# Two-layer hybrid block: sparse and differential attention, state-space path, feed-forward network

A Trainium2 kernel in Tile, and a series of changes to it. Each change is traced through the code, then its result is given.

`kernel_body` runs `first`, `second` and `ffn` over 256 tokens of width 2048, with transposed activations kept as a float32r high part and low part. `gemm` streams weight blocks by DMA into `w32`, splits them into `wh` and `wl` on the scalar and vector engines, and `mm3` issues three matmuls per call into `acc` banks, which an `evac` function reads at the end. Attention, compression and state-space work is written as Python generators; `wunit` calls `step` after each half unit, and `step` spends credit to emit the next pieces of the generator at the head of `queue`. `drain` runs generators to their end. Tiles come from tagged rings such as `ev`, `bv`, `pT` and `pS`, and semaphores generated from the tile accesses order the engines.

## The inputs

The reference program's inputs, by name, type and shape:

~~~text
x: float32 [1, 256, 2048]
c: float32 [1, 2048]
positions: int32 [1, 256]
w_ada: float32 [1, 2048, 6144]
b_ada: float32 [1, 6144]
g_pre: float32 [1, 2048]
g_post: float32 [1, 2048]
w_in: float32 [1, 2048, 11824]
pe_ck: float32 [1, 32, 64]
pe_cv: float32 [1, 32, 64]
w_ck1: float32 [1, 2048, 256]
w_ck2: float32 [1, 256, 64]
w_cv1: float32 [1, 2048, 256]
w_cv2: float32 [1, 256, 64]
w_br_a: float32 [1, 1024, 2048]
w_br_b: float32 [1, 1024, 2048]
w_out: float32 [1, 2048, 2048]
norm1_w_2: float32 [1, 2048]
w_in_2: float32 [1, 2048, 8192]
lam_re_2: float32 [1, 64, 64]
lam_im_2: float32 [1, 64, 64]
log_step_2: float32 [1, 64]
ssm_b_re_2: float32 [1, 64, 64, 16]
ssm_b_im_2: float32 [1, 64, 64, 16]
ssm_c_re_2: float32 [1, 64, 16, 64]
ssm_c_im_2: float32 [1, 64, 16, 64]
ssm_d_2: float32 [1, 1024]
w_glu_2: float32 [1, 1024, 1024]
b_glu_2: float32 [1, 1024]
q_norm_w_2: float32 [1, 64]
k_norm_w_2: float32 [1, 64]
lambda_q1_2: float32 [1, 64]
lambda_k1_2: float32 [1, 64]
lambda_q2_2: float32 [1, 64]
lambda_k2_2: float32 [1, 64]
subln_w_2: float32 [1, 128]
w_proj_ssm_2: float32 [1, 1024, 2048]
w_proj_attn_2: float32 [1, 1024, 2048]
w_out_2: float32 [1, 2048, 2048]
rel_bias_2: float32 [32, 8]
norm2_w_2: float32 [1, 2048]
w_ffn_gate_2: float32 [1, 2048, 5632]
w_ffn_up_2: float32 [1, 2048, 5632]
w_ffn_down_2: float32 [1, 5632, 2048]
~~~

## The kernel

This version passes the check below. Parts that the changes do not touch are left out, as marked.

~~~python
import math
from contextlib import ExitStack
import numpy as np
import concourse.bass as bass
import concourse.tile as tile
from concourse import mybir
from concourse._compat import with_exitstack
F = mybir.dt.float32
R = mybir.dt.float32r
BF = mybir.dt.bfloat16
I32 = mybir.dt.int32
AF = mybir.ActivationFunctionType
ALU = mybir.AluOpType
AX = mybir.AxisListType
P = 128
S = 256
D = 2048
NEG = -1e30
TWO_PI = 2.0 * math.pi
MAGIC = 12582912.0
GELU_C = math.sqrt(2.0 / math.pi)
SUB, ADD, MUL, MAX = ALU.subtract, ALU.add, ALU.mult, ALU.max
def _pi_parts():
    parts, rest = [], np.longdouble("6.283185307179586476925286766559005768")
    for bits in (8, 9, 10):
        e = math.floor(math.log2(float(rest)))
        q = np.longdouble(2.0) ** (e - bits + 1)
        c = np.floor(rest / q) * q
        parts.append(float(c))
        rest = rest - c
    parts.append(float(np.float32(rest)))
    return parts
PI_PARTS = _pi_parts()
class K:
    def __init__(self, ctx, tc, a, out, dbg=None):
        self.tc, self.nc, self.a, self.out, self.dbg = tc, tc.nc, a, out, dbg
        self.queue, self.credit = [], 0.0
        ec = ctx.enter_context
        self.cst = ec(tc.tile_pool(name="cst", bufs=1))
        self.wp = ec(tc.tile_pool(name="wp", bufs=1))
        self.io = ec(tc.tile_pool(name="io", bufs=1))
        self.sm = ec(tc.tile_pool(name="sm", bufs=4))
        self.ps = ec(tc.tile_pool(name="ps", bufs=1, space=bass.MemoryType.PSUM))
        self.dr = ec(tc.tile_pool(name="dr", bufs=1, space=bass.MemoryType.DRAM))
    def step(self):
        if self.queue:
            self.credit += self.queue[0][1]
        while self.queue and self.credit > 0:
            try:
                self.credit -= next(self.queue[0][0])
            except StopIteration:
                self.queue.pop(0)
        if not self.queue:
            self.credit = 0.0
    def drain(self, keep=0):
        while len(self.queue) > keep:
            for _ in self.queue.pop(0)[0]:
                pass
        self.credit = min(self.credit, 0.0)
    def later(self, gen, rate, at=None):
        self.queue.insert(len(self.queue) if at is None else at, (gen, rate))
    def d(self, name, ap):
        if self.dbg is not None and name in self.dbg:
            self.nc.sync.dma_start(self.dbg[name], ap)
    def acc(self):
        return self.ps.tile([P, 512], F, tag="acc", name="acc", bufs=4)
    def pS(self):
        return self.ps.tile([P, 512], F, tag="pS", name="pS", bufs=2)
    def pT(self):
        return self.ps.tile([P, 512], F, tag="pT", name="pT", bufs=2)
    def ev(self, shape=(P, 512), dtype=F):
        return self.io.tile(list(shape), dtype, tag="ev", name="ev", bufs=3)
    def bv(self, shape=(P, 512), dtype=F):
        return self.io.tile(list(shape), dtype, tag="bv", name="bv", bufs=3)
    def small(self, n, name="small", shape=None):
        return self.sm.tile(shape or [P, n], F, tag=f"sm{n}", name=name, bufs=6)
    def split(self, n=2):
        wh = self.wp.tile([P, 2, 512], R, tag="wh", name="wh", bufs=3)
        wl = self.wp.tile([P, 2, 512], R, tag="wl", name="wl", bufs=3)
        return wh, wl
    def w32(self):
        return self.wp.tile([P, 4, 512], F, tag="w32", name="w32", bufs=3)
    def mm3(self, acc, xh, xl, wh, wl, start, stop):
        mm = self.nc.tensor.matmul
        mm(acc, xh, wh, start=start, stop=False)
        mm(acc, xh, wl, start=False, stop=False)
        mm(acc, xl, wh, start=False, stop=stop)
    def wunit(self, w, g, u):
        nc = self.nc
        w32 = self.w32()
        nc.sync.dma_start(w32, w[g, u])
        for h in range(2):
            wh, wl = self.split()
            src = w32[:, 2 * h:2 * h + 2, :]
            nc.scalar.copy(wh, src)
            nc.vector.tensor_tensor(wl, src, wh.bitcast(F), op=SUB)
            for kk in range(2):
                yield 4 * u + 2 * h + kk, wh[:, kk, :], wl[:, kk, :]
            self.step()
    def gemm(self, x, w, g, evac, units=None, k0=0, bank=None):
        xh, xl = x
        units = units if units is not None else range(w.shape[1])
        bank = bank or self.acc
        accs = [bank(), bank()]
        last = 4 * units[-1] + 3
        first = 4 * units[0]
        for u in units:
            for k, wh, wl in self.wunit(w, g, u):
                for t in range(2):
                    c = slice(t * P, t * P + P)
                    self.mm3(accs[t], xh[:, k - k0, c], xl[:, k - k0, c], wh, wl, k == first, k == last)
        for t in range(2):
            evac(t, accs[t])
# ... lines 114 to 129 left out
    def transpose(self, dst, src, rows=P):
        self.nc.tensor.transpose(dst, src, self.ident[:rows, :rows])
    def t4(self, src):
        p = self.pT()
        for i in range(4):
            self.transpose(p[:, i * P:i * P + P], src[:, i * P:i * P + P])
        return p
    def hilo(self, h, l, src, scale=1.0):
        nc = self.nc
        if scale == 1.0:
            nc.scalar.copy(h, src)
            nc.vector.tensor_tensor(l, src, h.bitcast(F), op=SUB)
        else:
            nc.scalar.activation(h, src, AF.Copy, scale=scale)
            nc.vector.scalar_tensor_tensor(l, src, scale, h.bitcast(F), op0=MUL, op1=SUB)
    def rsqrt(self, out, ss, n, eps):
        w = ss.shape[-1]
        m = self.small(w, "ms", list(ss.shape))
        self.nc.vector.tensor_scalar(m, ss, 1.0 / n, eps, op0=MUL, op1=ADD)
        self.nc.gpsimd.tensor_tensor(out, m, self.mhalf[:, :w], op=ALU.pow)
    def sincos(self, sin, cos, ang, shape):
        nc, sm = self.nc, self.sm
        k = sm.tile(shape, F, tag="sck", name="sck", bufs=1)
        r = sm.tile(shape, F, tag="scr", name="scr", bufs=1)
# ... lines 154 to 165 left out
    def rope(self, x, cc, ss, half):
        nc = self.nc
        sh = list(x.shape)
        n = sh[1]
        t = self.sm.tile([P, n, 2 * half], F, tag="ropet", name="ropet", bufs=2)
        u = self.sm.tile([P, n, 2 * half], F, tag="ropeu", name="ropeu", bufs=2)
        b = [P, n, 2 * half]
        h = [P, n, half]
        nc.vector.tensor_tensor(t, x[:, :, :2 * half], cc.to_broadcast(b), op=MUL)
        nc.vector.tensor_tensor(u[:, :, :half], x[:, :, half:2 * half], ss[:, :, :half].to_broadcast(h), op=MUL)
        nc.vector.tensor_tensor(u[:, :, half:], x[:, :, :half], ss[:, :, half:].to_broadcast(h), op=MUL)
        nc.vector.tensor_tensor(x[:, :, :2 * half], t, u, op=ADD)
    def rope_tables(self, ang, n, half, name):
        nc = self.nc
        sn = self.sm.tile([P, n, half], F, tag=name + "sn", name="sn", bufs=1)
        cc = self.cst.tile([P, n, 2 * half], F, name=name + "cc")
        ss = self.cst.tile([P, n, 2 * half], F, name=name + "ss")
        self.sincos(sn, cc[:, :, :half], ang, [P, n, half])
        nc.vector.tensor_copy(cc[:, :, half:], cc[:, :, :half])
        nc.vector.tensor_scalar(ss[:, :, :half], sn, -1.0, None, op0=MUL)
        nc.vector.tensor_copy(ss[:, :, half:], sn)
        return cc, ss
    def consts(self):
# ... lines 189 to 193 left out
        self.ident = c.tile([P, P], F, name="ident")
        ld(self.ident, a["c_ident"])
        self.ccol = c.tile([P, 16], F, name="ccol")
        ld(self.ccol, a["c_cols"])
        self.vec = c.tile([P, 6, 16], F, name="vec")
        ld(self.vec, a["vecs"])
        self.ones = c.tile([P, P], F, name="ones")
        nc.vector.memset(self.ones, 1.0)
        self.mhalf = c.tile([P, 16], F, name="mhalf")
        nc.vector.memset(self.mhalf, -0.5)
    def tables(self, m):
        nc, a, c = self.nc, self.a, self.cst
        ld = nc.scalar.dma_start
        posi = c.tile([P, 3], I32, name="posi")
        ld(posi, a["pos"])
        inv = c.tile([P, 24], F, name="inv")
        ld(inv, a["c_inv"])
        cm = c.tile([P, 2, 2, 32], F, name="cmask")
        ld(cm, a["c_cmp"])
        self.cmask = cm
        rm = c.tile([P, 10], F, name="rmask")
        ld(rm, a["c_rows"])
        self.rmask = rm
        self.pe = c.tile([P, 2, 16], F, name="pe")
        ld(self.pe, a["pe"])
        self.identb = c.tile([P, P], BF, name="identb")
# ... lines 220 to 222 left out
        self.cnt = m.tile([P, S], F, name="cnt")
        nc.scalar.dma_start(self.cnt, a["c_cnt"])
        self.maska = m.tile([P, 2, P], BF, name="maska")
        nc.vector.tensor_copy(self.maska[:, 0, :], mb[:, :P])
        nc.vector.tensor_copy(self.maska[:, 1, :], mb[:, :P])
        self.maskb = m.tile([P, S], BF, name="maskb")
        nc.vector.tensor_copy(self.maskb, mb[:, P:384])
        posf = c.tile([P, 3], F, name="posf")
        nc.vector.tensor_copy(posf, posi)
        anga = c.tile([P, 3, 8], F, name="anga")
        angb = c.tile([P, 2, 16], F, name="angb")
# ... lines 234 to 239 left out
    def first(self):
        with ExitStack() as ctx:
            self._first(ctx)
    def _first(self, ctx):
        tc, nc, a = self.tc, self.nc, self.a
        m = ctx.enter_context(tc.tile_pool(name="b1", bufs=1))
        H = self.io.tile([P, 16, S], R, tag="H", name="hH")
        L = self.io.tile([P, 16, S], R, tag="L", name="hL")
        x = (H, L)
        crow = m.tile([1, D], F, tag="S9", name="crow")
        nc.sync.dma_start(crow, a["c_row"])
        ab = m.tile([P, 2, 4, 512], F, tag="S23", name="ab")
        ab = [ab[:, 0], ab[:, 1], m.tile([P, 4, 512], F, tag="S6", name="ab2")]
        nc.sync.dma_start(ab[0], a["w_ada_ss"][0, 0])
        xT = m.tile([P, 16, S], F, tag="S8", name="xT")
        for i in range(4):
            nc.sync.dma_start(xT[:, 4 * i:4 * i + 4, :], a["xT"][:, 4 * i:4 * i + 4, :])
        cb = m.tile([P, 4, 512], F, tag="S0", name="cb")
# ... lines 258 to 261 left out
        sq = m.tile([P, 2, 4, S], F, tag="S1", name="sq")
# ... lines 263 to 279 left out
        rb = m.tile([P, S], F, name="rbc")
        nc.scalar.copy(rb, prb[:, :S])
        b1 = self.cst.tile([P, 16], F, name="b1")
        nc.vector.tensor_scalar(b1, self.vec[:, 1, :], 1.0, None, op0=ADD)
        accs = [self.acc() for _ in range(4)] + [self.pS() for _ in range(2)]
        gs = m.tile([P, 16, 2], F, name="gs")
        parts = {}
        for tag, pool, gg in (("S1", m, (0, 1)), ("X", self.io, (2, 3)), ("S9", m, (4, 5))):
            pt = pool.tile([P, 2, 2, 512], F, tag=tag, name="part" + tag)
# ... lines 289 to 306 left out
        for j in range(16):
            for s in range(2):
# ... lines 309 to 312 left out
                for q in range(2):
                    e = m.tile([P, 2, 512], F, tag="junk", name="junk")
# ... lines 315 to 343 left out
        def second_half(g, evac):
            def ev(t, acc):
                nc.vector.tensor_tensor(parts[g][:, t, :], acc, parts[g][:, t, :], op=ADD)
                evac(t, parts[g][:, t, :])
            self.gemm(x, a["w_in"], g, ev, units=[3])
        self.tables(m)
        kc2 = m.tile([P, 2, 4, S], F, tag="S0", name="kc2")
        qk = m.tile([P, 2, 8, S], F, tag="S23", name="qk")
        qaT = qk[:, 0]
        kT = qk[:, 1].rearrange("p (g b) s -> p g b s", b=2)
        vA = m.tile([P, 2, 2, S], F, name="vA")
# ... lines 355 to 374 left out
        def roped_T(dst, g, nh, tab, half):
            def evac(t, acc):
                e = self.ev()
                nc.scalar.copy(e, acc)
                self.rope(e.rearrange("p (h d) -> p h d", h=nh), tab[0][:, t:t + 1, :], tab[1][:, t:t + 1, :], half)
                p4 = self.t4(e)
                nc.vector.tensor_copy(dst[:, 4 * g:4 * g + 4, t * P:t * P + P], p4.rearrange("p (g q) -> p g q", g=4))
            return evac
        def ga_gates():
# ... lines 384 to 398 left out
            gaT = m.tile([48, S], F, name="gaT")
# ... lines 400 to 403 left out
            gate = m.tile([P, 2, 48], F, name="gate")
# ... lines 405 to 408 left out
        def gate_row(gacc):
            for k in range(16):
# ... lines 411 to 413 left out
                for q in range(4):
                    c = slice(q * 512, q * 512 + 512)
                    if k == 0:
                        nc.vector.tensor_scalar(gacc[:, c], wv[:, c], self.ccol[:, k:k + 1], None, op0=MUL)
                    else:
                        nc.vector.scalar_tensor_tensor(gacc[:, c], wv[:, c], self.ccol[:, k:k + 1], gacc[:, c],
                                                       op0=MUL, op1=ADD)
                    yield 0.6
            for n in range(4):
                c = slice(n * 512, n * 512 + 512)
                pg = self.pT()
                nc.tensor.matmul(pg, self.ones, gacc[:, c], start=True, stop=True)
                bg = self.bv()
                nc.sync.dma_start(bg, a["b_gate"][:, c].to_broadcast([P, 512]))
                gp = self.bv()
                nc.sync.dma_start(gp, a["g_post"][:, c].to_broadcast([P, 512]))
                nc.vector.tensor_tensor(bg, pg, bg, op=ADD)
# ... lines 431 to 435 left out
        box = {}
        self.later(self.compress(m, kc2, box), 1.0)
        def silu_T(dst, g):
            def evac(t, acc):
                th = self.ev()
                nc.scalar.activation(th, acc, AF.Tanh, scale=0.5)
                nc.vector.scalar_tensor_tensor(th, th, 1.0, acc, op0=ADD, op1=MUL)
                p4 = self.t4(th)
                nc.scalar.activation(dst[:, 4 * g:4 * g + 4, t * P:t * P + P],
                                     p4.rearrange("p (g q) -> p g q", g=4), AF.Copy, scale=0.5)
            return evac
        zaT = m.tile([P, 8, S], F, tag="S6", name="zaT")
# ... lines 448 to 450 left out
        oa = self.io.tile([P, 2, 8, S], R, tag="X", name="oa")
        self.later(self.attn_a(m, oa, qaT, kT, vA, box["kcT"], box["vV"], gate, zaT), 1.2)
        qbT = m.tile([P, 8, S], F, tag="S1", name="qbT")
        for g in range(2):
            second_half(4 + g, roped_T(qbT, g, 4, self.rb, 16))
        kbT = m.tile([P, 8, S], F, tag="S0", name="kbT")
        vB = m.tile([P, 2, 1024], F, tag="S9", name="vB")
# ... lines 458 to 462 left out
        zbT = m.tile([P, 8, S], F, tag="S6", name="zbT")
        for g in range(2):
            self.gemm(x, win, 10 + g, silu_T(zbT, g))
        ob = m.tile([P, 2, 8, S], R, tag="S23", name="ob")
        self.drain()
        self.later(self.attn_b(m, ob, qbT, kbT, vB, zbT), 1.2)
        tma = m.tile([P, 2, D], F, tag="S8", name="tma")
        for n in range(4):
# ... lines 471 to 475 left out
        gacc = m.tile([P, D], F, tag="S9", name="gacc")
        self.later(gate_row(gacc), 0.8)
        for n in range(4):
            c = slice(n * 512, n * 512 + 512)
            tb = {}
            def ev_mb(t, acc):
                tb[t] = m.tile([P, 512], F, tag="pts", name="tmb", bufs=2)
                nc.scalar.activation(tb[t], acc, AF.Tanh, scale=0.5)
            def ev_a(t, acc):
                nc.vector.scalar_tensor_tensor(tma[:, t, c], tma[:, t, c], 1.0, acc, op0=ADD, op1=MUL)
            def ev_b(t, acc):
                nc.vector.scalar_tensor_tensor(tb[t], tb[t], 1.0, acc, op0=ADD, op1=MUL)
                nc.vector.tensor_tensor(tma[:, t, c], tma[:, t, c], tb[t], op=ADD)
# ... lines 489 to 492 left out
        H2 = self.io.tile([P, 16, S], R, tag="H", name="mH")
        L2 = self.io.tile([P, 16, S], R, tag="L", name="mL")
# ... lines 495 to 500 left out
        x1 = self.x1 = self.io.tile([P, 2, D], F, tag="X", name="x1")
        nc.sync.dma_start(x1, a["x"])
        og = m.tile([P, 2, D], F, tag="S8", name="og")
        ss = self.cst.tile([P, 2, 4], F, name="ss0")
        for n in range(4):
            c = slice(n * 512, n * 512 + 512)
            def ev_o(t, acc):
                j = self.ev()
                nc.scalar.activation(j, acc, AF.Square, accum_out=ss[:, t, n:n + 1])
                nc.vector.tensor_tensor(og[:, t, c], acc, gacc[:, c], op=MUL)
# ... lines 511 to 515 left out
        H3 = self.io.tile([P, 16, S], R, tag="H", name="x1H")
        L3 = self.io.tile([P, 16, S], R, tag="L", name="x1L")
        ss1 = self.cst.tile([P, 2, 4], F, name="ss1")
# ... lines 519 to 526 left out
    def norm_T(self, H, L, n, t, src, v, ss):
        nc = self.nc
        p4 = self.t4(src)
        j = self.ev()
        nc.scalar.activation(j, src, AF.Square, accum_out=ss[:, t, n:n + 1])
        e = self.ev([P, 4, P])
        sc = self.vec[:, v, 4 * n:4 * n + 4].unsqueeze(2).to_broadcast([P, 4, P])
        nc.vector.tensor_tensor(e, p4.rearrange("p (g q) -> p g q", g=4), sc, op=MUL)
        cc = slice(t * P, t * P + P)
        self.hilo(H[:, 4 * n:4 * n + 4, cc], L[:, 4 * n:4 * n + 4, cc], e)
    def norm_r(self, ss):
        nc = self.nc
        r = self.cst.tile([P, 3, 2], F, name="rn")
        s1 = self.small(2, "s1")
        nc.vector.tensor_reduce(s1, ss, axis=AX.X, op=ADD)
        self.rsqrt(r[:, 0, :], s1, D, 1e-6)
        nc.vector.tensor_scalar(r[:, 1, :], r[:, 0, :], 0.5, None, op0=MUL)
        return r
    def gelu2(self, y, tmp, shape):
        nc = self.nc
        nc.vector.tensor_tensor(tmp, y, y, op=MUL)
        nc.vector.tensor_scalar(tmp, tmp, 0.044715, 1.0, op0=MUL, op1=ADD)
        nc.vector.tensor_tensor(tmp, tmp, y, op=MUL)
        nc.scalar.activation(tmp, tmp, AF.Tanh, scale=GELU_C)
        nc.vector.scalar_tensor_tensor(y, tmp, 1.0, y, op0=ADD, op1=MUL)
    def compress(self, m, kc2, box):
        nc, a = self.nc, self.a
        blk = m.tile([P, 2, 16, 4, 16], F, tag="S1", name="blk")
# ... lines 555 to 564 left out
        w2 = m.tile([P, 2, 2, 64], F, name="wc2")
        nc.scalar.dma_start(w2, a["w_c2"])
        kcT = m.tile([P, P], F, name="kcT")
        vV = m.tile([P, 8, P], F, tag="junk", name="vV")
# ... lines 569 to 578 left out
                    nc.tensor.matmul(ph[64 * br:64 * br + 64, :S], blk[:, br, kk].rearrange("p g c -> p (g c)"),
                                     ws[br][:, k, :], start=kk == 0, stop=kk == 15)
        yield 0.5
        h = self.bv([P, S])
        tmp = self.bv([P, S])
        nc.scalar.copy(h, ph[:, :S])
        self.gelu2(h, tmp, [P, S])
        yield 1.5
        ph = self.pT()
        for i in range(2):
            self.transpose(ph[:, P * i:P * i + P], h[:, P * i:P * i + P])
        hT2 = self.bv([P, 2, P])
        nc.vector.tensor_copy(hT2, ph[:, :S].rearrange("p (i n) -> p i n", i=2))
        for br in range(2):
            pt = hT2[:, :, 64 * br:64 * br + 64]
            if br == 0:
                hT = m.tile([P, 2, 4, 2, 16], F, tag="hT", name="hTk")
# ... lines 596 to 602 left out
                kk = m.tile([P, 1, 64], F, name="kcr")
                nc.scalar.copy(kk[:, 0, :], pk[:, :64])
                self.rope(kk, self.ra[0][:, 2:3, :], self.ra[1][:, 2:3, :], 8)
                kb = m.tile([P, 2, 64], F, name="kcb")
# ... lines 607 to 612 left out
            else:
                hT = m.tile([P, 2, 2, 2, 4, 16], F, tag="hT", name="hTv")
# ... lines 615 to 630 left out
    def attn_a(self, m, oa, qaT, kT, vA, kcT, vV, gate, zaT):
        nc = self.nc
        pcT = m.tile([P, 2, 2, P], F, name="pcT")
        for t in range(2):
            sc = m.tile([P, 16, 16], F, tag="csc", name="csc", bufs=1)
# ... lines 636 to 646 left out
            nc.vector.tensor_reduce(mx, sc, axis=AX.X, op=MAX)
            b3 = [P, 16, 16]
            nc.vector.tensor_tensor(sc, sc, mx.unsqueeze(2).to_broadcast(b3), op=SUB)
            nc.scalar.activation(sc, sc, AF.Exp, scale=0.125)
            nc.vector.tensor_tensor(sc, sc, self.cmask[:, 1, t:t + 1, :16].to_broadcast(b3), op=MUL)
            nc.vector.tensor_reduce(mx, sc, axis=AX.X, op=ADD)
            nc.vector.tensor_scalar(mx, mx, 1.0, None, op0=MAX)
            nc.vector.reciprocal(mx, mx)
            nc.vector.tensor_tensor(mx, mx, gate[:, t, :].rearrange("p (h c) -> p h c", c=3)[:, :, 0], op=MUL)
            nc.vector.tensor_tensor(sc, sc, mx.unsqueeze(2).to_broadcast(b3), op=MUL)
            pt = self.pT()
            for hf in range(2):
# ... lines 659 to 661 left out
        for pr in range(8):
            g = pr // 2
            for t in range(2):
# ... lines 665 to 671 left out
                for h2 in range(2):
# ... lines 673 to 679 left out
                    p = m.tile([P, 2, nk], F, tag="p", name="p", bufs=2)
# ... lines 681 to 693 left out
                    pts = m.tile([P, n, P], F, tag="pts", name="pts", bufs=2)
                    nc.scalar.copy(pts, pt[:, :n * P].rearrange("p (n q) -> p n q", n=n))
                    pTs.append(pts)
                    yield 1.2 if t else 0.8
                po = self.pT()
                nc.tensor.matmul(po[:, :P], vV[:, pr, :], pcT[:, t, pr // 4, :], start=True, stop=False,
                                 skip_group_check=True)
                for b in range(2):
                    for kb in range(t + 1):
                        for h2 in range(2):
                            nc.tensor.matmul(po[64 * h2:64 * h2 + 64, :P], vA[:, kb, b, g * 64:g * 64 + 64],
                                             pTs[h2][:, b * (t + 1) + kb, :], start=False,
                                             stop=b == 1 and kb == t, skip_group_check=True)
                e = self.bv([P, P])
                nc.vector.tensor_tensor(e, po[:, :P], zaT[:, pr, qs], op=MUL)
                self.hilo(oa[:, 0, pr, qs], oa[:, 1, pr, qs], e)
                yield 0.5
    def attn_b(self, m, ob, qbT, kbT, vB, zbT):
        nc = self.nc
        sc = 128.0 ** -0.5
        for h in range(8):
            pts = m.tile([P, 3, P], F, tag="pts", name="pts", bufs=2)
            for t in range(2):
# ... lines 717 to 725 left out
                p = m.tile([P, nk], F, tag="p", name="p", bufs=2)
# ... lines 727 to 732 left out
                for i in range(t + 1):
                    self.transpose(pt[:, i * P:i * P + P], p[:, i * P:i * P + P])
                nc.scalar.copy(pts[:, 2 * t:2 * t + 1, :] if t == 0 else pts[:, 1:3, :],
                               pt[:, :nk].rearrange("p (n q) -> p n q", n=t + 1))
                yield 1.2 if t else 0.8
            po = self.pT()
            vs = slice(h * P, h * P + P)
            nc.tensor.matmul(po[:, :S], vB[:, 0, vs], pts[:, 0:2, :].rearrange("p a b -> p (a b)"),
                             start=True, stop=True)
            nc.tensor.matmul(po[:, P:S], vB[:, 1, vs], pts[:, 2, :], start=False, stop=True, skip_group_check=True)
            e = self.bv([P, S])
            nc.vector.tensor_tensor(e, po[:, :S], zbT[:, h, :], op=MUL)
            self.hilo(ob[:, 0, h, :], ob[:, 1, h, :], e)
            yield 0.8
    def second(self):
        with ExitStack() as ctx:
            self._second(ctx)
    def ssm_pre(self, m, co):
        nc, a = self.nc, self.a
        q = m.tile([P, 3, 32], F, tag="TW", name="ssmq", bufs=2)
        nc.scalar.dma_start(q, a["ssm_q"])
        bb = m.tile([P, 2, 32, 16], F, name="ssmb")
        nc.scalar.dma_start(bb.rearrange("p r i c -> p r (i c)"), a["ssm_b"])
        cm = m.tile([P, 2, 32, 16], F, name="ssmc")
        nc.scalar.dma_start(cm.rearrange("p r i c -> p r (i c)"), a["ssm_c"])
        dg = m.tile([P, 24], F, name="ssmd")
        nc.scalar.dma_start(dg, a["ssm_dk"])
        zs = [m.tile([P, 2, 4, 2, 16], F, name=f"z{i}") for i in range(1)]
        kd = [m.tile([P, 2, P], F, name=f"kd{i}") for i in range(1)]
# ... lines 762 to 765 left out
        TT = nc.vector.tensor_tensor
        nc.vector.tensor_scalar(lr, lr, -1e-4, None, op0=ALU.min)
        nc.scalar.activation(ls, ls, AF.Exp)
        w = m.tile([P, 10, 32], F, tag="TW", name="ssmw", bufs=2)
# ... lines 770 to 775 left out
        A = m.tile([P, 2, 32, 8], F, name="apow")
# ... lines 777 to 782 left out
        nc.vector.reciprocal(den, den)
        nc.vector.tensor_scalar(nr, ar, 1.0, None, op0=SUB)
        TT(fr, nr, lr, op=MUL)
        TT(t0, ai, li, op=MUL)
# ... lines 787 to 789 left out
        TT(t0, nr, li, op=MUL)
        TT(fi, fi, t0, op=SUB)
        TT(fi, fi, den, op=MUL)
        yield 2.0
        for n in (1, 2, 4):
            tr = self.bv([P, 2, 32, 4])
            b = [P, 32, n]
            br = A[:, 0, :, n - 1:n].to_broadcast(b)
            bi = A[:, 1, :, n - 1:n].to_broadcast(b)
            TT(A[:, 0, :, n:2 * n], A[:, 0, :, :n], br, op=MUL)
            TT(tr[:, 0, :, :n], A[:, 1, :, :n], bi, op=MUL)
            TT(A[:, 1, :, n:2 * n], A[:, 0, :, :n], bi, op=MUL)
            TT(tr[:, 1, :, :n], A[:, 1, :, :n], br, op=MUL)
            TT(A[:, 0, :, n:2 * n], A[:, 0, :, n:2 * n], tr[:, 0, :, :n], op=SUB)
            TT(A[:, 1, :, n:2 * n], A[:, 1, :, n:2 * n], tr[:, 1, :, :n], op=ADD)
            yield 1.0
        A8 = m.tile([P, 3, 32], F, name="apow8")
        nc.vector.tensor_copy(A8[:, 0], A[:, 0, :, 7])
        nc.vector.tensor_scalar(A8[:, 1], A[:, 1, :, 7], -1.0, None, op0=MUL)
        nc.vector.tensor_copy(A8[:, 2], A[:, 1, :, 7])
        b3 = [P, 32, 16]
        frb, fib = fr.unsqueeze(2).to_broadcast(b3), fi.unsqueeze(2).to_broadcast(b3)
        t = [self.bv(b3) for _ in range(2)]
        TT(t[0], bb[:, 0], fib, op=MUL)
        TT(t[1], bb[:, 1], fib, op=MUL)
        for r in range(2):
            TT(bb[:, r], bb[:, r], frb, op=MUL)
            TT(bb[:, r], bb[:, r], t[1 - r], op=SUB if r == 0 else ADD)
        nc.vector.tensor_scalar(cm[:, 1], cm[:, 1], -1.0, None, op0=MUL)
        co += [A, A8, bb, cm, dg, zs, kd]
        yield 4.0
    def ssm(self, m, ud, co, yT, yhl):
        nc = self.nc
        A, A8, bb, cm, dg, zs, kd = co
        TT = nc.vector.tensor_tensor
        mm = nc.tensor.matmul
        A4 = [A[:, r].rearrange("p (q e) w -> p q e w", q=4) for r in range(2)]
        B4 = [bb[:, r].rearrange("p (q e) c -> p q e c", q=4) for r in range(2)]
        C4 = [cm[:, r].rearrange("p (q e) c -> p q e c", q=4) for r in range(2)]
        U2 = m.tile([P, 8, 16, 16], F, tag="Y2", name="U2")
        src = ud.rearrange("(c l) (q n) -> q c l n", l=8, q=4)
        for q in range(4):
            nc.gpsimd.dma_start(U2[32 * q:32 * q + 32].rearrange("p l b c -> p l (b c)"), src[q])
        uE = m.tile([P, 2, 2048], F, tag="S23", name="uE")
        u3 = uE[:, 0, :].rearrange("p (b q c) -> p b q c", b=16, q=4)
        E = uE[:, 1, :].rearrange("p (c r i) -> p c r i", r=2, i=32)
        for b4 in range(4):
            p = self.pT()
            x = self.bv([P, 4, P])
            nc.scalar.copy(x.rearrange("p b (l c) -> p l b c", l=8), U2[:, ::-1, 4 * b4:4 * b4 + 4, :])
            for j in range(4):
                self.transpose(p[:, j * P:j * P + P], x[:, j, :])
# ... lines 842 to 844 left out
        for e in range(8):
            W = m.tile([P, 1152], F, tag="VW", name="W", bufs=2)[:, :1024].rearrange(
                "p (r q l c) -> p r q l c", r=2, q=4, l=8)
            sh = [P, 4, 7, 16]
            for r in range(2):
                nc.scalar.copy(W[:, r, :, 0, :], B4[r][:, :, e, :])
                x, y = self.bv([P, 512]), self.bv([P, 512])
                x, y = (v[:, :448].rearrange("p (q l c) -> p q l c", q=4, l=7) for v in (x, y))
                br, bi = (B4[s][:, :, e, :].unsqueeze(2).to_broadcast(sh) for s in (r, 1 - r))
                pr, pi = (A4[s][:, :, e, 0:7].unsqueeze(3).to_broadcast(sh) for s in (0, 1))
                TT(x, pr, br, op=MUL)
                TT(y, pi, bi, op=MUL)
                TT(W[:, r, :, 1:, :], x, y, op=SUB if r == 0 else ADD)
                yield 1.6
            WT = m.tile([P, 2, 4, P], F, tag="TW", name="WT", bufs=2)
# ... lines 860 to 876 left out
        for c in range(2, 32):
            t0 = m.tile(b2, F, tag="sc0", name="sc0", bufs=2)
            t1 = m.tile(b2, F, tag="sc1", name="sc1", bufs=2)
# ... lines 880 to 884 left out
        Y2 = m.tile([P, 8, 16, 16], F, tag="Y2", name="Y2")
        def taps(e):
            V = m.tile([P, 1152], F, tag="VW", name="V", bufs=2).rearrange("p (r q l c) -> p r q l c", r=2, q=4, l=9)
            sh = [P, 4, 8, 16]
            for r in range(2):
                nc.scalar.copy(V[:, r, :, 0, :], C4[r][:, :, e, :])
                x, y = self.bv([P, 4, 8, 16]), self.bv([P, 4, 8, 16])
                cr, ci = (C4[s][:, :, e, :].unsqueeze(2).to_broadcast(sh) for s in (r, 1 - r))
                pr, pi = (A4[s][:, :, e, :].unsqueeze(3).to_broadcast(sh) for s in (0, 1))
                TT(x, pr, cr, op=MUL)
                TT(y, pi, ci, op=MUL)
                TT(V[:, r, :, 1:, :], x, y, op=ADD if r == 0 else SUB)
                yield 1.8
            z, k = zs[0], kd[0]
# ... lines 899 to 910 left out
            kw = self.dr.tile([P, S], F, name=f"kw{e}")
            nc.gpsimd.dma_start(kw, k.rearrange("p z n -> p (z n)"))
            T = m.tile([P, 8, P], F, tag="TW", name="T", bufs=2)
# ... lines 914 to 920 left out
        def outputs(e, V, T):
            for g2 in range(2):
                h = slice(64 * g2, 64 * g2 + 64)
                p = self.pS() if g2 == 0 else self.pT()
                for q in range(4):
                    mm(p[32 * q:32 * q + 32, :P], u3[:, 2 * e + g2, q, :], T[:, 2 * q + g2, :], start=True, stop=False,
                       tile_position=(0, 32 * q))
                for r in range(2):
                    for q in range(4):
                        mm(p[32 * q:32 * q + 32, :P], E[h, :, r, 8 * q + e], V[h, r, q, 1:].rearrange("p l c -> p (l c)"),
                           start=False, stop=r == 1, tile_position=(64 * g2, 32 * q))
                nc.scalar.copy(Y2[:, :, 2 * e + g2, :], p[:, :P].rearrange("p (l c) -> p l c", l=8))
            if e % 2 == 1:
                self.gelu2(Y2[:, :, 2 * e - 2:2 * e + 2, :], self.bv([P, 8, 4, 16]), None)
                yield 2.2
        held = None
        for e in range(8):
# ... lines 938 to 942 left out
        for b in range(2):
            y = m.tile([P, 1152], F, tag="VW", name="yT", bufs=2)[:, :1024].rearrange("p (q n) -> p q n", q=4)
            yT.append(y)
            yv = y.rearrange("p q (c l) -> p l q c", l=8)
            for l in range(0, 8, 4):
                p = self.pT()
                for j in range(4):
                    self.transpose(p[:, j * P:j * P + P], Y2[:, l + j, 8 * b:8 * b + 8, :].rearrange("p b c -> p (b c)"))
                nc.scalar.copy(yv[:, l:l + 4], p.rearrange("p (l q c) -> p l q c", l=4, q=4))
            yield 0.1
        y2 = m.tile([P, 2, 8, S], R, tag="S23", name="yhl")
        yhl += [y2[:, 0], y2[:, 1]]
        for b in range(2):
            for q in range(0, 4, 2):
                k = slice(2 * q + b, 2 * q + b + 3, 2)
                self.hilo(y2[:, 0, k, :], y2[:, 1, k, :], yT[b][:, q:q + 2, :], 0.5)
                yield 0.6
    def _second(self, ctx):
        tc, nc, a = self.tc, self.nc, self.a
        m = ctx.enter_context(tc.tile_pool(name="b2", bufs=1))
        x, win, r1 = self.x, a["w_in_2"], self.r1
        x1 = self.x1
        self.xd = self.dr.tile([P, 2, D], F, name="xd")
        hb = m.tile([P, 8], F, name="hb")
        nc.scalar.dma_start(hb, a["ssm_bg"])
        nc.vector.tensor_scalar(hb, hb, 0.5, None, op0=MUL)
        ud = self.dr.tile([S, 1024], F, name="ud")
        def ev_u(g):
            def evac(t, acc):
                e = self.ev()
                nc.scalar.activation(e, acc, AF.Copy, scale=r1[:, 0, t:t + 1])
                nc.gpsimd.dma_start(ud[t * P:t * P + P, 512 * g:512 * g + 512], e)
            return evac
        co = []
        self.later(self.ssm_pre(m, co), 1.0)
        for g in range(2):
            self.gemm(x, win, g, ev_u(g))
        self.drain()
        lv = self.ev([P, 4, 64])
        nc.scalar.dma_start(lv, a["lam"].to_broadcast([P, 4, 64]))
        lp = self.ev([P, 2, 64])
        nc.vector.tensor_tensor(lp, lv[:, 0::2, :], lv[:, 1::2, :], op=MUL)
        ls = m.tile([P, 2], F, name="lams")
        nc.vector.tensor_reduce(ls, lp, axis=AX.X, op=ADD)
        nc.scalar.activation(ls, ls, AF.Exp)
        nlam = m.tile([P, 1], F, name="nlam")
        nc.vector.tensor_tensor(nlam, ls[:, 1:2], ls[:, 0:1], op=SUB)
        nc.vector.tensor_scalar(nlam, nlam, -(0.8 - 0.6), None, op0=ADD)
        qkw = m.tile([P, 3], F, name="qkw")
        nc.scalar.dma_start(qkw, a["qk_w"])
        wq = m.tile([P, 2], F, name="wq")
        nc.vector.tensor_scalar(wq[:, 0:1], qkw[:, 0:1], qkw[:, 1:2], 64.0 ** -0.5, op0=MUL, op1=MUL)
        nc.vector.tensor_scalar(wq[:, 1:2], qkw[:, 2:3], 1.0 - (0.8 - 0.6), None, op0=MUL)
        rel = m.tile([32, 8], F, name="rel")
        nc.scalar.dma_start(rel, a["rel"])
        hot = m.tile([32, 512], F, tag="S8", name="hot")
        nc.scalar.dma_start(hot, a["c_hot"])
        anti = m.tile([P, P], F, name="anti")
        nc.scalar.dma_start(anti, a["c_anti"])
        pb = self.pT()
        nc.tensor.matmul(pb[:8, :], rel, hot, start=True, stop=True)
        bv = self.ev([8, 512])
        nc.scalar.copy(bv, pb[:8, :])
        bd = self.dr.tile([8, 512], F, name="bd")
        nc.scalar.dma_start(bd, bv)
        nc.gpsimd.dma_start(self.xd, x1)
        qk = self.io.tile([P, 2, 8, S], F, tag="X", name="qk2")
        qT, kT = qk[:, 0], qk[:, 1]
        v2 = m.tile([P, 2, 1024], F, name="v2")
        def ev_qk(dst, g, w):
            def evac(t, acc):
                e = self.ev([P, 8, 64])
                ef = e.rearrange("p h d -> p (h d)")
                nc.scalar.activation(ef, acc, AF.Copy, scale=r1[:, 0, t:t + 1])
                sq = self.ev([P, 8, 64])
                nc.scalar.activation(sq.rearrange("p h d -> p (h d)"), acc, AF.Square, scale=r1[:, 0, t:t + 1])
                ss = self.small(8, "qks")
                nc.vector.tensor_reduce(ss, sq, axis=AX.X, op=ADD)
                rq = self.small(8, "qkr")
                self.rsqrt(rq, ss, 64, 1e-6)
                nc.vector.tensor_tensor(e, e, rq.unsqueeze(2).to_broadcast([P, 8, 64]), op=MUL)
                p4 = self.t4(ef)
                d = dst[:, 4 * g:4 * g + 4, t * P:t * P + P]
                pv = p4.rearrange("p (g q) -> p g q", g=4)
                if w is None:
                    nc.vector.tensor_copy(d, pv)
                else:
                    nc.scalar.activation(d, pv, AF.Copy, scale=w)
            return evac
        ya = m.tile([P, 2, 8, S], R, tag="S8", name="ya")
        yT, yhl = [], []
        self.later(self.ssm(m, ud, co, yT, yhl), 1.5)
        for g in range(2):
            self.gemm(x, win, 2 + g, ev_qk(qT, g, wq[:, 0:1]))
            self.gemm(x, win, 4 + g, ev_qk(kT, g, None))
            self.gemm(x, win, 6 + g, lambda t, acc: nc.scalar.activation(
                v2[:, t, g * 512:g * 512 + 512], acc, AF.Copy, scale=r1[:, 0, t:t + 1]))
            self.later(self.attn_d(m, g, ya, qT, kT, v2, nlam, wq, bd, anti), 1.4, at=max(len(self.queue) - 1, 0))
        tg = self.dr.tile([8, 2, P, 512], F, name="tg")
        for n in range(8):
            def ev_gate(t, acc):
                e = self.ev()
                nc.scalar.activation(e, acc, AF.Tanh, scale=r1[:, 1, t:t + 1])
                nc.gpsimd.dma_start(tg[n, t], e)
            self.gemm(x, win, 8 + n, ev_gate)
        self.drain(1)
        def gates(n):
            gt = [self.ev(), self.ev()]
            for t in range(2):
                nc.sync.dma_start(gt[t], tg[n, t])
            return gt
        m1 = self.io.tile([P, 2, D], F, tag="X", name="m1")
# ... lines 1055 to 1057 left out
            def ev_pa(t, acc):
                nc.vector.scalar_tensor_tensor(m1[:, t, c], gt[t], 1.0, acc, op0=ADD, op1=MUL)
# ... lines 1060 to 1062 left out
        y2 = m.tile([P, 2, 8, S], R, tag="S8", name="y2")
        for g in range(2):
            def ev_glu(n, acc):
                k = 4 * g + n
                e = self.ev([P, S])
                nc.scalar.activation(e, acc, AF.Tanh, scale=0.5, bias=hb[:, k:k + 1])
                nc.vector.scalar_tensor_tensor(e, e, 1.0, yT[k % 2][:, k // 2, :], op0=ADD, op1=MUL)
                self.hilo(y2[:, 0, k, :], y2[:, 1, k, :], e, 0.25)
            self.gemm_b(yhl, a["w_glu_2"], g, ev_glu)
        self.d("y2", y2.bitcast(F)[:, 0])
        H = self.io.tile([P, 16, S], R, tag="H", name="m2H")
        L = self.io.tile([P, 16, S], R, tag="L", name="m2L")
# ... lines 1075 to 1077 left out
            def ev_ps(t, acc):
                nc.vector.scalar_tensor_tensor(gt[t], gt[t], 1.0, acc, op0=ADD, op1=MUL)
                nc.vector.tensor_tensor(gt[t], gt[t], m1[:, t, c], op=ADD)
                p4 = self.t4(gt[t])
                cc = slice(t * P, t * P + P)
                self.hilo(H[:, 4 * n:4 * n + 4, cc], L[:, 4 * n:4 * n + 4, cc],
                          p4.rearrange("p (g q) -> p g q", g=4), 0.5)
            self.gemm((y2[:, 0], y2[:, 1]), a["w_proj_ssm_2"], n, ev_ps)
        H2 = self.io.tile([P, 16, S], R, tag="H", name="x2H")
        L2 = self.io.tile([P, 16, S], R, tag="L", name="x2L")
        ss = self.cst.tile([P, 2, 4], F, name="ss2")
        x1 = self.x1 = self.io.tile([P, 2, D], F, tag="X", name="x2")
# ... lines 1090 to 1092 left out
            def ev_o(t, acc):
                nc.vector.tensor_tensor(x1[:, t, c], acc, x1[:, t, c], op=ADD)
# ... lines 1095 to 1101 left out
    def attn_d(self, m, h4, ya, qT, kT, v2, nlam, wq, bd, anti):
        nc = self.nc
        if True:
            eo = [m.tile([P, 512], F, tag="eo", name="eo", bufs=2) for _ in range(2)]
            for hh in range(4):
                h = 4 * h4 + hh
                src = bd[h:h + 1, 0:1]
                tt = self.bv([P, S])
                nc.gpsimd.dma_start(tt, bass.AP(tensor=src.tensor, offset=src.offset, ap=[[1, P], [1, S]]))
                pj = self.pT()
                nc.tensor.matmul(pj[:, :S], anti, tt, start=True, stop=True)
                bias = m.tile([P, P + S], F, tag="bias", name="bias")
# ... lines 1114 to 1116 left out
                p = m.tile([P, 2, P + S], F, tag="p", name="p", bufs=2)
                sp = [self.pS(), self.pS()]
                for t in range(2):
                    for mm in range(2):
                        hp = slice(64 * mm, 64 * mm + 64)
                        o = sp[mm][:, :P] if t == 0 else sp[mm][:, P:P + S]
                        nc.tensor.matmul(o, qT[hp, h, t * P:t * P + P], kT[hp, h, :P * t + P], start=True, stop=True)
                for mm in range(2):
# ... lines 1125 to 1145 left out
                pts = m.tile([P, 3, P], F, tag="pts", name="pts", bufs=1)
# ... lines 1147 to 1157 left out
            for t in range(2):
# ... lines 1159 to 1163 left out
                nc.vector.scalar_tensor_tensor(ya[:, 1, 4 * h4:4 * h4 + 4, c], pv, wq[:, 1:2], hd.bitcast(F),
                                               op0=MUL, op1=SUB)
                yield 4.0
    def subnorm(self, o):
        nc = self.nc
        b = [P, 4, P]
        c = self.bv(b)
        big = 2.0 ** 60
        nc.vector.tensor_scalar(c, o, big, -big, op0=ALU.min, op1=MAX)
        nc.scalar.activation(c, c, AF.Square)
        s1 = self.small(4, "sn1")
        nc.vector.tensor_reduce(s1, c, axis=AX.X, op=ADD)
        d = self.bv(b)
        nc.scalar.activation(d, o, AF.Square, scale=2.0 ** -70)
        s2 = self.small(4, "sn2")
# ... lines 1179 to 1194 left out
    def ffn(self):
        with ExitStack() as ctx:
            tc, nc, a = self.tc, self.nc, self.a
            m = ctx.enter_context(tc.tile_pool(name="ff", bufs=1))
            x, r2, x2 = self.x, self.r2, self.x1
            base = 0
            for part, nf in enumerate((6, 5)):
                aT = m.tile([P, 2, 4 * nf, S], R, tag="aT", name="aT")
                for f in range(nf):
                    sg = {}
                    def ev_g(t, acc):
                        sg[t] = m.tile([P, 512], F, tag="sg", name="sg", bufs=4)
                        nc.scalar.activation(sg[t], acc, AF.Silu, scale=r2[:, 0, t:t + 1])
                    def ev_u(t, acc):
                        nc.vector.scalar_tensor_tensor(sg[t], acc, r2[:, 0, t:t + 1], sg[t], op0=MUL, op1=MUL)
                        p4 = self.t4(sg[t])
                        cc = slice(t * P, t * P + P)
                        self.hilo(aT[:, 0, 4 * f:4 * f + 4, cc], aT[:, 1, 4 * f:4 * f + 4, cc],
                                  p4.rearrange("p (g q) -> p g q", g=4))
# ... lines 1214 to 1217 left out
                    def ev_d(t, acc):
                        nc.vector.tensor_tensor(x2[:, t, c], acc, x2[:, t, c], op=ADD)
                        if part == 1:
                            nc.sync.dma_start(self.out[t, :, c], x2[:, t, c])
# ... lines 1222 to 1225 left out
def kernel_body(ctx: ExitStack, tc: tile.TileContext, a, out, dbg=None):
    k = K(ctx, tc, a, out, dbg)
    k.consts()
    k.first()
    k.second()
    k.ffn()
def _blocked(w):
    kk, n = w.shape
    return np.ascontiguousarray(w.reshape(kk // 512, 4, P, n // 512, 512).transpose(3, 0, 2, 1, 4))
def _cols(v):
    return v.reshape(-1, P).T
# ... lines 1237 to 1244 left out
    def cnt(dist):
        return np.where(dist >= 0, (dist <= 128).astype(f) + (dist % 4 == 0) + (dist % 16 == 0), 0.0).astype(f)
# ... lines 1247 to 1262 left out
def _lay(i):
# ... lines 1264 to 1295 left out
    def gp(v):
        return v.reshape((32, 2) + v.shape[1:]).reshape((32, P) + v.shape[2:])
# ... lines 1298 to 1305 left out
    o["ssm_dk"] = np.concatenate([dk, np.tile(np.eye(16, dtype=np.float32), (8, 1))], axis=1)
    o["qk_w"] = np.stack([np.tile(sq["q_norm_w_2"], 2), np.tile(sq["k_norm_w_2"], 2), sq["subln_w_2"]], axis=1)
# ... lines 1308 to 1314 left out
def kernel(**inputs):
# ... lines 1316 to 1320 left out
    for name, v in lay.items():
        arrays[f"in_{name}_dram"] = v
        args[name] = nc.dram_tensor(f"in_{name}_dram", v.shape, mybir.dt.from_np(v.dtype), kind="ExternalInput").ap()
    out = nc.dram_tensor("out_0_dram", (2, P, D), F, kind="ExternalOutput").ap()
# ... lines 1325 to 1329 left out
~~~

## The check

Each version is built for the chip and then run in the instruction-level simulator with its race detector on. The run must end, and the outputs must be finite and agree with the reference within bounds. A version can fail by a data race (a PSUM bank conflict among them), a semaphore race, a deadlock, NaN or inf, wrong values, a read of memory that it has not written, or a refusal by the build. The simulator fills memory that was never written with NaN and refuses most reads of bytes that still belong to an earlier tile. Tile gives a tile its slot at its first write; tiles of one tag take their slots in the order in which the code first writes them, while other ready work may be reordered; a deadlock over slots is found when the kernel is built.

## Change 1, to the kernel above

~~~diff
--- before.py
+++ after.py
@@ -792,7 +792,7 @@
         TT(fi, fi, den, op=MUL)
         yield 2.0
         for n in (1, 2, 4):
-            tr = self.bv([P, 2, 32, 4])
+            tr = self.ev([P, 2, 32, 4])
             b = [P, 32, n]
             br = A[:, 0, :, n - 1:n].to_broadcast(b)
             bi = A[:, 1, :, n - 1:n].to_broadcast(b)
@@ -809,12 +809,13 @@
         nc.vector.tensor_copy(A8[:, 2], A[:, 1, :, 7])
         b3 = [P, 32, 16]
         frb, fib = fr.unsqueeze(2).to_broadcast(b3), fi.unsqueeze(2).to_broadcast(b3)
-        t = [self.bv(b3) for _ in range(2)]
-        TT(t[0], bb[:, 0], fib, op=MUL)
+        t = [self.ev(b3) for _ in range(4)]
+        TT(t[0], bb[:, 0], frb, op=MUL)
         TT(t[1], bb[:, 1], fib, op=MUL)
-        for r in range(2):
-            TT(bb[:, r], bb[:, r], frb, op=MUL)
-            TT(bb[:, r], bb[:, r], t[1 - r], op=SUB if r == 0 else ADD)
+        TT(t[2], bb[:, 1], frb, op=MUL)
+        TT(t[3], bb[:, 0], fib, op=MUL)
+        TT(bb[:, 0], t[0], t[1], op=SUB)
+        TT(bb[:, 1], t[2], t[3], op=ADD)
         nc.vector.tensor_scalar(cm[:, 1], cm[:, 1], -1.0, None, op0=MUL)
         co += [A, A8, bb, cm, dg, zs, kd]
         yield 4.0
~~~

The change makes `ssm_pre` take `tr` and its product tiles from `ev` rather than `bv`, and computes four separate products in `t` before writing `bb`. Two things are to be checked: whether each of the four `t` tiles can get a slot of `ev` with `bufs=3` before its first write, and whether every product reads `bb[:, 0]` and `bb[:, 1]` before either is overwritten.

`ev` is a ring with `bufs=3`. `t = [self.ev(b3) for _ in range(4)]` names four tiles, and slots go at first writes: `TT(t[0], bb[:, 0], frb, op=MUL)`, `TT(t[1], bb[:, 1], fib, op=MUL)` and `TT(t[2], bb[:, 1], frb, op=MUL)` take three. `TT(t[3], bb[:, 0], fib, op=MUL)` is a fourth first write with no slot free. The last read of `t[0]` and `t[1]` is `TT(bb[:, 0], t[0], t[1], op=SUB)`; that of `t[2]` is `TT(bb[:, 1], t[2], t[3], op=ADD)`.

All four product lines stand above both writes of `bb`, so the values would be right. That same order closes the circle. The `SUB` line overwrites `bb[:, 0]`, which the `t[3]` line reads, so it must follow that read. The `ADD` line reads `t[3]` itself.

So `t[3]` waits for a slot, and both lines that would free one wait for `t[3]`: three slots held, four needed. Later `ev` tiles, such as `e` in `ev_u`, queue behind `t[3]`, so `acc` banks stay unread and the gemm stops as well.

Verdict: it deadlocks.

Result: the version deadlocked.

~~~text
DeadlockException: Deadlock detected!
Tile ev_7251 (needed by I-7255, InstTensorTensor from kernel.py::816) is waiting for a slot of tag 'ev' (without tag= or offset=, a tile's tag is its name) of pool 'io' (bufs=3); all of that tag's slots are held by ev_7248, ev_7249, ev_7250.
Tile acc_7440 (needed by I-7448, InstMatmult from kernel.py::85) is waiting for a slot of tag 'acc' (without tag= or offset=, a tile's tag is its name) of pool 'ps' (bufs=4); all of that tag's slots are held by acc_7038, acc_7039, acc_7265, acc_7266.
Tile w32_7792 (needed by I-7793, InstDMACopy from kernel.py::91) is waiting for a slot of tag 'w32' (without tag= or offset=, a tile's tag is its name) of pool 'wp' (bufs=3); all of that tag's slots are held by w32_7528, w32_7606, w32_7678.
[cut]
~~~

## Change 2, to the kernel above

This one passes the check and is taken as given; some later changes start from it.

~~~diff
--- before.py
+++ after.py
@@ -1031,7 +1031,7 @@
             return evac
         ya = m.tile([P, 2, 8, S], R, tag="S8", name="ya")
         yT, yhl = [], []
-        self.later(self.ssm(m, ud, co, yT, yhl), 1.5)
+        self.later(self.ssm(m, ud, co, yT, yhl), 1.2)
         for g in range(2):
             self.gemm(x, win, 2 + g, ev_qk(qT, g, wq[:, 0:1]))
             self.gemm(x, win, 4 + g, ev_qk(kT, g, None))
~~~

## Change 3, on top of change 2

~~~diff
--- before.py
+++ after.py
@@ -888,7 +888,7 @@
             sh = [P, 4, 8, 16]
             for r in range(2):
                 nc.scalar.copy(V[:, r, :, 0, :], C4[r][:, :, e, :])
-                x, y = self.bv([P, 4, 8, 16]), self.bv([P, 4, 8, 16])
+                x, y = self.ev([P, 4, 8, 16]), self.ev([P, 4, 8, 16])
                 cr, ci = (C4[s][:, :, e, :].unsqueeze(2).to_broadcast(sh) for s in (r, 1 - r))
                 pr, pi = (A4[s][:, :, e, :].unsqueeze(3).to_broadcast(sh) for s in (0, 1))
                 TT(x, pr, cr, op=MUL)
@@ -931,7 +931,7 @@
                            start=False, stop=r == 1, tile_position=(64 * g2, 32 * q))
                 nc.scalar.copy(Y2[:, :, 2 * e + g2, :], p[:, :P].rearrange("p (l c) -> p l c", l=8))
             if e % 2 == 1:
-                self.gelu2(Y2[:, :, 2 * e - 2:2 * e + 2, :], self.bv([P, 8, 4, 16]), None)
+                self.gelu2(Y2[:, :, 2 * e - 2:2 * e + 2, :], self.ev([P, 8, 4, 16]), None)
                 yield 2.2
         held = None
         for e in range(8):
~~~

The change moves `x` and `y` in `taps`, and the `gelu2` scratch in `outputs`, from the `bv` ring to the `ev` ring. Two things are to be checked: whether these tiles could get `ev` slots if `gt` from `gates` were held across a `gemm` that steps `ssm`, and whether each is last read without waiting on work that needs a later `ev` tile.

`gates` takes two of the three `ev` slots, written by `nc.sync.dma_start(gt[t], tg[n, t])` and, in the `m1` loop, last read in `ev_pa`; by the `ev_ps` loop `ssm` has ended, since `gemm_b(yhl, ...)` reads what its last pieces write. A `taps` pass emitted by `self.step()` inside that gemm would give `x` the third slot, and `y` would be a fourth tile that waits for `gt[0]`. `ev_pa(0, accs[0])` needs `gt[0]`, an `acc` bank fed from `wh` and `wl`, and the slot of `m1`, whose tag `X` the `attn_d` reads of `qk` used before `self.drain(1)` returned. None of these needs `y`, and the remaining gemm work is ready work that may be placed ahead of it. `gt[0]` would be freed and `y` would proceed.

The last read of `x` and `y` is `TT(V[:, r, :, 1:, :], x, y, op=ADD if r == 0 else SUB)`, before `yield 1.8`. Its other operand `V` already has its `VW` slot from the copy above. The `gelu2` scratch is one tile, last read by `scalar_tensor_tensor` before `yield 2.2`, and between its uses only `Y2` is touched.

So these tiles stay open across no yield, and in code order `ev_gate` or `ev_qk` meets a ring they do not occupy. Each shape is 512 floats, so the ring keeps its size.

Verdict: it passes the check.

Result: the version passed the check.

## Change 4, on top of change 2

~~~diff
--- before.py
+++ after.py
@@ -835,7 +835,7 @@
         E = uE[:, 1, :].rearrange("p (c r i) -> p c r i", r=2, i=32)
         for b4 in range(4):
             p = self.pT()
-            x = self.bv([P, 4, P])
+            x = self.ev([P, 4, P])
             nc.scalar.copy(x.rearrange("p b (l c) -> p l b c", l=8), U2[:, ::-1, 4 * b4:4 * b4 + 4, :])
             for j in range(4):
                 self.transpose(p[:, j * P:j * P + P], x[:, j, :])
@@ -848,7 +848,7 @@
             sh = [P, 4, 7, 16]
             for r in range(2):
                 nc.scalar.copy(W[:, r, :, 0, :], B4[r][:, :, e, :])
-                x, y = self.bv([P, 512]), self.bv([P, 512])
+                x, y = self.ev([P, 512]), self.ev([P, 512])
                 x, y = (v[:, :448].rearrange("p (q l c) -> p q l c", q=4, l=7) for v in (x, y))
                 br, bi = (B4[s][:, :, e, :].unsqueeze(2).to_broadcast(sh) for s in (r, 1 - r))
                 pr, pi = (A4[s][:, :, e, 0:7].unsqueeze(3).to_broadcast(sh) for s in (0, 1))
~~~

The change moves the transpose source `x` in the `b4` loop of `ssm`, and `x` and `y` of the `W` loop, from `bv` to `ev`. Two things are to be checked: whether `x` and the `ev_qk` tiles obtain their `ev` and `pT` slots without waiting on each other, and whether the `W` loop's tiles can get slots beside any `gt` pair held when it runs.

In the `b4` loop `x` takes its `ev` slot at `nc.scalar.copy(x.rearrange(...), U2...)`, and its last reads are the four transposes into `p`, a `pT` tile. `ev_qk` takes `e` and `sq`; `e` is last read by the transposes of `self.t4(ef)` into `p4`, also `pT`. `p4` is freed by `nc.scalar.activation(d, pv, AF.Copy, scale=w)` or `nc.vector.tensor_copy(d, pv)`, neither of which takes an `ev` tile. If `p` waits for a `p4`, that `p4` waits on earlier `pT` tiles and on an `e` written earlier than `x`; if `p4` waits for `p`, the `x` that `p` reads comes before that `e` in the `ev` order. Both chains run to earlier lines. With one `x`, one `e` and one `sq`, the three slots suffice.

In the `W` loop `x` and `y` are last read by `TT(W[:, r, :, 1:, :], x, y, op=SUB if r == 0 else ADD)`, before `yield 1.6`. Beside a `gt` pair `x` would be third and `y` fourth. `y` would wait for `ev_pa` to read `gt[0]`; that line needs only `gt[0]`, an `acc` bank and `m1`, and nothing from `W`. The gemm would finish without `y`, then `y` would get its slot.

Verdict: it passes the check.

Result: the version passed the check.

## Change 5, to the kernel above

~~~diff
--- before.py
+++ after.py
@@ -579,15 +579,15 @@
                     nc.tensor.matmul(ph[64 * br:64 * br + 64, :S], blk[:, br, kk].rearrange("p g c -> p (g c)"),
                                      ws[br][:, k, :], start=kk == 0, stop=kk == 15)
         yield 0.5
-        h = self.bv([P, S])
-        tmp = self.bv([P, S])
+        h = self.ev([P, S])
+        tmp = self.ev([P, S])
         nc.scalar.copy(h, ph[:, :S])
         self.gelu2(h, tmp, [P, S])
         yield 1.5
         ph = self.pT()
         for i in range(2):
             self.transpose(ph[:, P * i:P * i + P], h[:, P * i:P * i + P])
-        hT2 = self.bv([P, 2, P])
+        hT2 = self.ev([P, 2, P])
         nc.vector.tensor_copy(hT2, ph[:, :S].rearrange("p (i n) -> p i n", i=2))
         for br in range(2):
             pt = hT2[:, :, 64 * br:64 * br + 64]
~~~

The change makes `compress` take `h`, `tmp` and `hT2` from the `ev` ring instead of the `bv` ring. Two things are to be checked: whether evacuations such as `roped_T` can get their `ev` tiles while `h` or `hT2` is held across a yield, and whether the `pT` tiles that release `h` can be written without waiting on an evacuation that needs its slot.

In `compress`, `h` and `tmp` take two of the three `ev` slots. `tmp` is last read inside `gelu2`, by `nc.vector.scalar_tensor_tensor(y, tmp, 1.0, y, op0=ADD, op1=MUL)`, before `yield 1.5`; only `h` stays open there. `hT2` is first written by `nc.vector.tensor_copy(hT2, ...)`, below the transposes that are the last reads of `h`, so the two never need slots together. `compress` therefore holds one slot at such a yield and leaves two. `gemm` calls `evac` after its unit loop, and each `roped_T` or `silu_T` call takes one tile, `e` or `th`, whose last read is in `self.t4`.

`h` is released by two transposes into `ph = self.pT()`, a ring of two. An evacuation placed between puts its `p4` there first. That `p4` is freed by `nc.vector.tensor_copy(dst[...], p4...)` in `roped_T` or by the `AF.Copy` activation in `silu_T`, neither of which takes an `ev` tile, and its transposes need an `e` or `th` that draws on the two remaining slots. For its slot such a tile waits on `tmp` or an earlier evacuation's tile, and a `p4` on an earlier `pT` tile, so `ph` gets its bank and `h` is freed.

The new tiles are 256 floats against 512 in the ring, so no pool grows.

Verdict: it passes the check.

Result: the version passed the check.
